# A change to a kernel

A Trainium2 kernel in raw Bass. Each change is traced through the code before it is run; then its result is given, and at the end why.

## The inputs

From the reference program:

~~~python
D_MODEL = 1024
BATCH = 1
SEQ = 256
DEPTH = 1
N_MEM = 256
N_HEADS_A = 8
HEAD_DIM_A = 64
WIDTH_A = N_HEADS_A * HEAD_DIM_A
DILATED_PATTERNS = ((128, 1), (512, 4), (2048, 16))
N_HEADS_B = 8
QK_NOPE_DIM = 64
QK_ROPE_DIM = 32
V_DIM_B = 64
WIDTH_B = N_HEADS_B * V_DIM_B
Q_LORA_RANK = 256
KV_LORA_RANK = 128
ROPE_THETA = 10000.0
MIX_WIDTH = WIDTH_A + WIDTH_B
IN_PROJ_WIDTH = 3 * WIDTH_A + Q_LORA_RANK + KV_LORA_RANK + QK_ROPE_DIM
NUM_BUCKETS = 32
MAX_DISTANCE = 1024
N_HEADS_MEM = 4
HEAD_DIM_MEM = D_MODEL // N_HEADS_MEM
N_EXPERTS = 32
TOP_K = 4
D_EXPERT = D_MODEL
SWIGLU_LIMIT = 7.0
SWIGLU_ALPHA = 1.702
EXPERT_BLOCK = 256
Q_BLOCK = 128
EPS = 1e-6
NEG_INF = -1e30
kernel_name = "hybrid_dilated_mla_moe_encoder"
_drawn_inputs = setup_inputs
def setup_inputs(seed: int = 0) -> dict:
    key = jax.random.key(seed)
    ks = jax.random.split(key, 32)
    f32 = jnp.float32
    L = DEPTH
    def nrm(k, shape, scale):
        return jax.random.normal(k, shape, f32) * scale
    def gain(k, shape):
        return 1.0 + 0.05 * jax.random.normal(k, shape, f32)
    x = nrm(ks[0], (BATCH, SEQ, D_MODEL), 1.0)
    mem = nrm(ks[1], (BATCH, N_MEM, D_MODEL), 1.0)
    positions = (jnp.arange(SEQ, dtype=jnp.int32)[None, :]
                 + jax.random.randint(ks[2], (BATCH, 1), 0, 1024, dtype=jnp.int32))
    return {
        "x": x,
        "mem": mem,
        "positions": positions,
        "g_mix": gain(ks[3], (L, D_MODEL)),
        "w_in": nrm(ks[4], (L, D_MODEL, IN_PROJ_WIDTH), D_MODEL ** -0.5),
        "g_q_a": gain(ks[5], (L, Q_LORA_RANK)),
        "w_q_b": nrm(ks[6], (L, Q_LORA_RANK, N_HEADS_B * (QK_NOPE_DIM + QK_ROPE_DIM)), Q_LORA_RANK ** -0.5),
        "g_kv_a": gain(ks[7], (L, KV_LORA_RANK)),
        "w_kv_b": nrm(ks[8], (L, KV_LORA_RANK, N_HEADS_B * (QK_NOPE_DIM + V_DIM_B)), KV_LORA_RANK ** -0.5),
        "rel_bias": nrm(ks[9], (NUM_BUCKETS, N_HEADS_A), 0.5),
        "g_out_a": gain(ks[10], (L, WIDTH_A)),
        "g_out_b": gain(ks[11], (L, WIDTH_B)),
        "w_o": nrm(ks[12], (L, MIX_WIDTH, D_MODEL), MIX_WIDTH ** -0.5),
        "g_xattn": gain(ks[13], (L, D_MODEL)),
        "g_mem": gain(ks[14], (L, D_MODEL)),
        "w_mq": nrm(ks[15], (L, D_MODEL, D_MODEL), D_MODEL ** -0.5),
        "w_mkv": nrm(ks[16], (L, D_MODEL, 2 * D_MODEL), D_MODEL ** -0.5),
        "w_mo": nrm(ks[17], (L, D_MODEL, D_MODEL), D_MODEL ** -0.5),
        "g_moe": gain(ks[18], (L, D_MODEL)),
        "w_router": nrm(ks[19], (L, D_MODEL, N_EXPERTS), D_MODEL ** -0.5),
        "b_router": nrm(ks[20], (L, N_EXPERTS), 0.01),
        "w_gate_up": nrm(ks[21], (L, N_EXPERTS, D_MODEL, 2 * D_EXPERT), D_MODEL ** -0.5),
        "b_gate_up": nrm(ks[22], (L, N_EXPERTS, 2 * D_EXPERT), 0.02),
        "w_down": nrm(ks[23], (L, N_EXPERTS, D_EXPERT, D_MODEL), D_EXPERT ** -0.5),
        "b_down": nrm(ks[24], (L, N_EXPERTS, D_MODEL), 0.02),
        "g_final": gain(ks[25], (D_MODEL,)),
    }
def setup_inputs(seed=0):
    import zlib
    import numpy as np
    out = dict(_drawn_inputs(seed))
    spreads = {}
    factors = {'g_xattn': 3.959, 'g_mem': 2.746, 'b_gate_up': 6.829, 'b_down': 7.861, 'b_router': 3.597}
    for name, (base, spread) in spreads.items():
        noise = np.random.default_rng([zlib.crc32(name.encode()), seed]).standard_normal(out[name].shape)
        drawn = base * np.exp(spread * noise) if base else spread * noise
        out[name] = __import__('jax').numpy.asarray(drawn.astype(out[name].dtype))
    for name, factor in factors.items():
        out[name] = (out[name] * factor).astype(out[name].dtype)
    return out
~~~

## The kernel

This version passes the check below. Parts that the changes do not touch are left out, as marked.

~~~python
import concourse.bass as bass
from concourse import mybir
from contextlib import ExitStack
import numpy as np
P = 128
D = 1024
SEQ = 256
TT = SEQ // P
KC = D // P
HEADS, DH = 8, 64
WA = HEADS * DH
QL, KVL = 256, 128
ROPE, NOPE = 32, 64
DQB = NOPE + ROPE
ZW = 3 * WA + QL + KVL + ROPE
ZN = ZW // 4
MH, MDH = 4, 256
NB = 32
NE, TOPK = 32, 4
BLK = 64
NOVF = SEQ * TOPK // BLK
NITEM = NE + NOVF
ROWS = 2
# ... lines 24 to 30 stand in the diff
LAST_UP, LAST_DOWN = (NE - 1) * NCH + NGU - 1, NE * NCH - 1
EPS = 1e-6
NORMS = ("x", "mem", "z", "o", "h", "h2", "f")
# ... lines 34 to 42 left out
C_ID = 0
C_UP = C_ID + P
C_IOTA = C_UP + P
C_EXP = C_IOTA + SEQ
# ... lines 47 to 49 left out
C_ITEM = C_MOD + NE
C_END = C_ITEM + NITEM
# ... lines 52 to 57 stand in the diff
    c[:, C_ID:C_ID + P] = np.eye(P)
    for t in range(TT):
# ... lines 60 to 62 left out
    c[:, C_UP:C_UP + P] = p[:, None] < p[None, :]
# ... lines 64 to 70 left out
def encoder_kernel(nc, x, xT, mem, pos, pos_col, posk, consts, log_counts, w_in, w_q_b, w_kv_b, rel_cur, rel_prev, w_o,
# ... lines 72 to 74 left out
    i32, u32 = mybir.dt.int32, mybir.dt.uint32
    ALU = mybir.AluOpType
    ACT = mybir.ActivationFunctionType
    X = mybir.AxisListType.X
    ctx = ExitStack()
    with ctx:
        def sb(name, cols, dt=f32):
# ... lines 82 to 91 stand in the diff
        trig = sb("trig", 6 * 32)
        def region(r, lo, n):
            return ring[:, r * SLOT + lo:r * SLOT + lo + n]
# ... lines 95 to 103 stand in the diff
            return ap.rearrange("p (t d) -> p t d", t=t)
        def slot(j):
            return region(j % NSLOT, 0, SLOT)
        def slot_pair(j):
            return region(j % NSLOT, 0, 2 * SLOT)
# ... lines 109 to 120 left out
        def over(ap, shape):
            return ap.to_broadcast(shape)
        ident = cst[:, C_ID:C_ID + P]
        def win(k, lo=0, n=ZW):
# ... lines 125 to 140 left out
        znT = spl(region(6, 2560, 3 * SEQ), 3)
        rope_t = region(6, 3328, 4 * HEADS * ROPE // 2)
        square_s = spl(region(6, 2560, 2 * SEQ), 2)
        square_sum = spl(region(6, 3072, 2 * SEQ), 2)
        qT_m = spl(region(6, 0, KC * SEQ), KC)
        bgu_raw = region(6, 2048, 2 * D)
# ... lines 147 to 174 stand in the diff
        probT = region(6, 0, 2048).rearrange("p (j g m q) -> p j g m q", j=2, g=2, m=TT)
        warm = prob_area(2816, 256).bitcast(bf16)
# ... lines 177 to 185 stand in the diff
        bank = [quad[:, 512 * i:512 * (i + 1)] for i in range(4)]
        y_banks = ctx.enter_context(nc.psum_tensor("y_banks", [P, 2048], f32))
        bank += [y_banks[:, 512 * i:512 * (i + 1)] for i in range(4)]
# ... lines 189 to 195 stand in the diff
            kvb_ready kT_mm kT_ready v_mm v_ready aT_mm qTa_ready kTa_ready steps_ready bias_mm bias_ev counts_in
            ropek_ready q96_mm q96_ready k96_mm k96_ready s_mm s_read e_ready p_ready pT_mm pT_act pT_vec pv_mm
            oT_ready osq_ready oss_pool ocol_mm ocol_read wo_mm h_ready h_sq
            hT_mm hTs_ready qm_mm qm_ready sm_mm mmax_ready em_ready pm_ready pmT_mm pmT_ready
# ... lines 200 to 206 stand in the diff
        ld_eighth = [ctx.enter_context(nc.semaphore(f"ld_eighth{k}")) for k in range(KC)]
        ld_mkv = [ctx.enter_context(nc.semaphore(f"ld_mkv{k}")) for k in range(KC)]
        ld_tail = {LAST_UP: ld_eighth[0:4], LAST_DOWN: ld_eighth[4:8]}
        ld_slot = [ctx.enter_context(nc.semaphore(f"ld_slot{i}")) for i in range(NSLOT)]
# ... lines 211 to 235 stand in the diff
                    for i, n in enumerate(NORMS)}
        nwt = st(112, 4)
# ... lines 238 to 247 stand in the diff
        WO_BANKS = (0, 1, 2, 3, 6, 4, 5, 7)
        def sums_through(c):
# ... lines 250 to 252 left out
        def _(sp):
            half_row = ZW // 2
            sp.dma_start(work[:, FRONT - G_END:FRONT + SEQ], xT[:, 0:G_END + SEQ]).then_inc(S["ld_first"], 16)
            sp.dma_start(win(0, 0, half_row), w_in[0:P, 0:half_row]).then_inc(ld_eighth[0], 16)
            sp.dma_start(win(0, half_row, ZW - half_row), w_in[0:P, half_row:ZW]).then_inc(S["ld_half"], 16)
            sp.dma_start(nT_flat[:, SEQ:KC // 2 * SEQ], xT[:, G_END + SEQ:G_END + KC // 2 * SEQ]).then_inc(S["ld_xT_lo"], 16)
            sp.dma_start(win(1), w_in[P:2 * P, :]).then_inc(ld_eighth[1], 16)
            sp.dma_start(nT_flat[:, KC // 2 * SEQ:KC * SEQ], xT[:, G_END + KC // 2 * SEQ:]).then_inc(S["ld_xT_hi"], 16)
            for k in range(2, KC):
                sp.dma_start(win(k), w_in[k * P:(k + 1) * P, :]).then_inc(ld_eighth[k], 16)
                if k == 2:
                    for t in range(TT):
                        sp.dma_start(h[:, t, :], x[t * P:(t + 1) * P, :]).then_inc(S["ld_x"], 16)
                if k == 3:
                    sp.dma_start(cst[:, :], consts).then_inc(S["ld_cst"], 16)
                    sp.dma_start(log_m, log_counts).then_inc(S["ld_cst"], 16)
                if k == 4:
                    sp.dma_start(v_mem, mem.rearrange("(t p) d -> p t d", p=P)).then_inc(S["ld_mem"], 16)
            for k in range(KC):
                sp.dma_start(wmkv(k), w_mkv[k * P:(k + 1) * P, :]).then_inc(ld_mkv[k], 16)
                if k == 1:
                    sp.dma_start(wqb, w_q_b.rearrange("(c p) n -> p c n", p=P)).then_inc(S["ld_lora"], 16)
                    sp.dma_start(wkvb, w_kv_b).then_inc(S["ld_lora"], 16)
            wgu = w_gate_up.rearrange("e c p n -> c p e n")
            wdn = w_down.rearrange("e c p n -> c p e n")
            def load_chunk(j):
                e, c = divmod(j, NCH)
                src = wgu[c // 2, :, e, :] if c < NGU else wdn[0, :, e, :]
                sp.dma_start(slot(j), src[:, c % 2 * SLOT:(c % 2 + 1) * SLOT]).then_inc(ld_slot[j % NSLOT], 16)
            def load_quarter(j, q, landed):
                e, c = divmod(j, NCH)
                src = wgu[c // 2, :, e, :] if c < NGU else wdn[0, :, e, :]
                lo = c % 2 * SLOT + q * D
                sp.dma_start(slot(j)[:, q * D:(q + 1) * D], src[:, lo:lo + D]).then_inc(landed, 16)
            sp.wait_ge(S["bias_mm"], 32)
            load_chunk(1)
            sp.wait_ge(S["v_mm"], 4)
            sp.dma_start(wo, w_o.rearrange("(c p) n -> p c n", p=P)).then_inc(S["ld_wo"], 16)
            sp.dma_start(wmq, w_mq.rearrange("(c p) n -> p c n", p=P)).then_inc(S["ld_wmq"], 16)
# ... lines 292 to 298 stand in the diff
            load_chunk(0)
            sp.wait_ge(S["wo_mm"], 8)
# ... lines 301 to 306 stand in the diff
            sp.wait_ge(S["bgu_ready"], 1)
            load_chunk(6)
            sp.wait_ge(S["om_mm"], MH)
            load_chunk(7)
            load_chunk(10)
            sp.wait_ge(S["wm_mm"], 4)
# ... lines 313 to 318 stand in the diff
                e, c = divmod(j - NSLOT, NCH)
                for q in range(4):
                    if q < 3:
                        sp.wait_ge(S["parts_used"], lasts[e] * 6 + (3 * (c // NGU) + q + 1))
                    else:
                        slot_free(j, lasts)
                    load_quarter(j, q, ld_slot[j % NSLOT])
            def slot_free(j, lasts):
                e, c = divmod(j - NSLOT, NCH)
# ... lines 328 to 339 stand in the diff
                        sp.dma_start(slot_pair(j), src).then_inc(ld_slot[j % NSLOT], 16)
                    elif j in QUARTERED:
                        refill_in_quarters(j, lasts)
                    elif j in ld_tail:
                        slot_free(j, lasts)
                        for q in range(4):
                            load_quarter(j, q, ld_tail[j][q])
# ... lines 347 to 354 stand in the diff
                else:
                    sp.wait_ge(S["fin_ready"], (1, None, 2, 3)[i])
                sp.dma_start(out[t * P:(t + 1) * P, n * 512:(n + 1) * 512], h[:, t, n * 512:(n + 1) * 512]).then_inc(S["st_out"], 16)
            sp.wait_ge(S["st_out"], 16 * 4)
        @block.scalar
        def _(act):
            act.wait_ge(S["ld_first"], 16)
            act.dma_start(poscol_i[:, :], pos_col).then_inc(S["ld_small"], 16)
            act.dma_start(posrow_i[:, :], pos.rearrange("(a n) -> a n", a=1).to_broadcast([P, SEQ])).then_inc(S["ld_small"], 16)
            act.dma_start(posk_i[:, :], posk).then_inc(S["ld_small"], 16)
            act.dma_start(relc[:, :], rel_cur).then_inc(S["ld_small"], 16)
            act.dma_start(relp[:, :], rel_prev).then_inc(S["ld_small"], 16)
            act.dma_start(brow, b_router.rearrange("(a n) -> a n", a=1).to_broadcast([P, NE])).then_inc(S["ld_small"], 16)
# ... lines 368 to 373 left out
            for t in range(TT):
                act.wait_ge(S["ld_x"], 32)
# ... lines 376 to 378 left out
            act.wait_ge(S["ld_mem"], 16)
# ... lines 380 to 386 left out
            for i in range(0, 8, 2):
                act.wait_ge(S["z_mm"], i + 1)
                act.activation(z[:, i // 4, (i % 4) * ZN:(i % 4 + 1) * ZN], bank[i][:, 0:ZN], ACT.Copy,
                               scale=stats_of["x"][3][:, i // 4:i // 4 + 1]).then_inc(S["z_act"], 1)
            act.wait_ge(S["z_act"], 4)
            act.wait_ge(S["z_vec"], 4)
            for t in range(TT):
                act.activation(spare[:, t * 512:t * 512 + QL], z[:, t, 3 * WA:3 * WA + QL], ACT.Square,
                               accum_out=stats_of["z"][0][:, t:t + 1]).then_inc(S["z_sq"], 1)
                act.activation(spare[:, t * 512 + QL:t * 512 + QL + KVL], z[:, t, 3 * WA + QL:3 * WA + QL + KVL],
                               ACT.Square, accum_out=stats_of["z"][0][:, 2 + t:3 + t]).then_inc(S["z_sq"], 1)
            root("z", 4)
            def mem_keys(j, b):
                act.wait_ge(S["kT_mm"], j + 1)
                act.activation(kT_mem[:, 2 * j:2 * j + 2, :], spl(bank[b][:, :], 2), ACT.Copy).then_inc(S["kT_ready"], 1)
# ... lines 402 to 408 left out
            for j in range(4):
                act.wait_ge(S["qb_mm"], j + 1)
                t, n = divmod(j, 2)
                act.activation(qb[:, t, n * 384:(n + 1) * 384], bank[j][:, 0:384], ACT.Copy,
                               scale=stats_of["z"][3][:, t:t + 1]).then_inc(S["qb_ready"], 1)
            for j in range(2):
                act.wait_ge(S["aT_mm"], j + 1)
                act.activation(qT_a[:, 2 * j:2 * j + 2, :], spl(bank[j][:, :], 2), ACT.Copy,
                               scale=-DH ** -0.5).then_inc(S["qTa_ready"], 1)
# ... lines 418 to 421 left out
            for j in range(4):
                act.wait_ge(S["q96_mm"], j + 1)
                act.activation(qT96[0:DQB, 2 * j:2 * j + 2, :], spl(bank[j][0:DQB, :], 2), ACT.Copy,
                               scale=DQB ** -0.5).then_inc(S["q96_ready"], 1)
# ... lines 426 to 428 left out
            def exponentials(c):
# ... lines 430 to 432 left out
                for g in range(2):
                    for t in range(TT):
                        u = 4 * c + 2 * g + t
                        src = score[c % NSET][:, g, t, :] if c < 4 else score_banks[:, c % 2, g, t, :]
                        ins = act.activation(score[c % NSET][:, g, t, :], src, ACT.Exp, bias=nmax[:, u:u + 1],
                                             scale=-1.0 if c < 4 else 1.0, accum_out=den[:, u:u + 1])
# ... lines 439 to 469 left out
            for j in range(4):
                act.wait_ge(S["qm_mm"], j + 1)
                act.activation(qT_m[:, 2 * j:2 * j + 2, :], spl(bank[4 + j][:, :], 2), ACT.Copy,
                               scale=MDH ** -0.5).then_inc(S["qm_ready"], 1)
            def mem_transposed(v):
# ... lines 475 to 477 left out
                act.activation(probT_m[:, v % 2, :, :], spl(bank[2 + v % 2][:, :], 2), ACT.Copy).then_inc(S["pmT_ready"], 1)
            def mem_out(v):
                act.wait_ge(S["om_mm"], v + 1)
                act.activation(oT_m[:, 2 * v:2 * v + 2, :], spl(bank[4 + v % 2][:, :], 2), ACT.Copy).then_inc(S["om_ready"], 1)
            act.wait_ge(S["rs_ready"], SCALES["h"])
            for u in range(MH * TT):
# ... lines 484 to 486 left out
                act.activation(prob_m[:, u % NL, :], bank[(0, 1, 6, 7)[u % 4]][:, 0:SEQ], ACT.Exp, bias=nm8[:, u:u + 1],
                               scale=stats_of["h"][3][:, u % TT:u % TT + 1],
# ... lines 489 to 497 left out
            def half_squared(t, n):
                act.wait_ge(S["h2_ready"], 2 * t + n + 1)
                act.activation(square_late[n], h[:, t, n * 512:(n + 1) * 512], ACT.Square, scale=D ** -0.5,
                               accum_out=stats_of["h2"][0][:, 2 * t + n:2 * t + n + 1]).then_inc(S["h2_sq"], 1)
# ... lines 502 to 508 left out
            def gathered_copy(w):
                act.wait_ge(S["gathered"], w + 1)
                act.activation(xg_s, bank[2][:, :], ACT.Copy).then_inc(S["xg_copied"], 1)
            act.wait_ge(S["gate_in"], 1)
            for t in range(TT):
                act.activation(eg[:, t, :], top[:, t, 0:TOPK], ACT.Exp, bias=nmax0[:, t:t + 1],
                               accum_out=esum[:, t:t + 1])
# ... lines 516 to 522 stand in the diff
                act.wait_ge(S["gate_ready"], w + 1)
                act.activation(sig_s, gate_s, ACT.Sigmoid, scale=ALPHA).then_inc(S["sig_ready"], 1)
                gathered_copy(w + 1)
                act.wait_ge(S["hid_mm"], w + 1)
                act.activation(hT, bank[2][:, :], ACT.Copy).then_inc(S["hid_ready"], 1)
                act.wait_ge(S["chunks_used"], w * NCH + NCH)
                act.wait_ge(S["scattered"], w + 1)
                act.activation(o_s, bank[3][:, :], ACT.Copy).then_inc(S["out_copied"], 1)
                act.wait_ge(S["gsel_mm"], w + 1)
                act.activation(gsel, bank[2][:, 0:TT * P], ACT.Copy).then_inc(S["gsel_ready"], 1)
            fetch_table(4, ACT.Sqrt)
            ss, ms, y0, rs = stats_of["f"]
            act.wait_ge(S["y_done"], 1)
            act.activation(spare[:, 0:512], bank[4][:, :], ACT.Square, scale=D ** -0.5,
                           accum_out=ss[:, 0:1]).then_inc(S["f_sq"], 1)
            act.wait_ge(S["y_done"], 2)
            act.activation(spare[:, D:2 * D], y_banks[:, D:2 * D], ACT.Square, scale=D ** -0.5,
                           accum_out=ss[:, 2:3]).then_inc(S["f_sq"], 1)
            root("f", 2)
            act.wait_ge(S["rs_ready"], SCALES["f"])
            act.activation(h[:, 0, 512:D], bank[5][:, :], ACT.Copy, scale=rs[:, 0:1]).then_inc(S["f_scaled"], 1)
        @block.gpsimd
        def _(pool):
            for c in range(NPAIR):
                if c % 4:
                    pool.wait_ge(S["osq_ready"], c + 1)
                    if c % 4 > 1:
                        pool.wait_ge(S["oss_pool"], sums_through(c - 1))
                    pool.tensor_tensor(square_sum[:, c // 4, :], square_sum[:, c // 4, :], square_s[:, c % 2, :],
                                       ALU.add).then_inc(S["oss_pool"], 1)
# ... lines 553 to 559 stand in the diff
        def _(dve):
            links = [0]
            def link(ins):
                links[0] += 1
                ins.then_inc(S["vec_chain"], 1)
                dve.wait_ge(S["vec_chain"], links[0])
            def mean_square(of, n, width):
                ss, ms = stats_of[of][0][:, 0:n], stats_of[of][1][:, 0:n]
                dve.tensor_scalar(ms, ss, 1.0 / width, EPS, ALU.mult, ALU.add).then_inc(S["ms_ready"], 1)
# ... lines 569 to 580 left out
            def gained(dst, mm, ready, col, banks, tiles=range(TT)):
                for i in [2 * t + b for t in tiles for b in range(2)]:
                    t, b = divmod(i, 2)
                    dve.wait_ge(mm, i + 1)
                    with_gain(dst[:, 4 * b:4 * b + 4, t * P:(t + 1) * P], spl(bank[banks[i]][:, :], 4),
                              col + 4 * b, 4, P).then_inc(ready, 1)
            dve.memset(warm, 0.0).then_inc(S["warm_ready"], 1)
            dve.wait_ge(S["ld_first"], 16)
            for k in range(KC):
                if k == 1:
                    dve.wait_ge(S["ld_xT_lo"], 16)
                if k == KC // 2:
                    dve.wait_ge(S["ld_xT_hi"], 16)
# ... lines 594 to 596 left out
            dve.wait_ge(S["ld_cst"], 32)
            dve.wait_ge(S["ld_small"], 96)
# ... lines 599 to 601 left out
            def bucket_steps(half_no):
                n = SEQ // 8
                keys = posk_f[:, half_no * n:(half_no + 1) * n]
                dve.scalar_tensor_tensor(steps[half_no], over(keys.unsqueeze(2), [P, n, SEQ]), cst[:, C_STEP:C_STEP + 1],
                                         over(posrow[:, :].unsqueeze(1), [P, n, SEQ]), ALU.subtract,
                                         ALU.is_ge).then_inc(S["steps_ready"], 1)
# ... lines 608 to 625 left out
            dve.tensor_scalar(red, red, -1.0, float(np.pi / 2), ALU.mult, ALU.add).then_inc(S["trig_in"], 1)
            link(dve.tensor_tensor(relc[:, :], relp[:, :], relc[:, :], ALU.subtract))
            for j in range(3):
                link(dve.tensor_copy(delta[:, :, j], relc[:, :]))
                if j < 2:
                    link(dve.tensor_tensor(relc[:, :], relc[:, :], delta[:, :, j], ALU.subtract))
            link(dve.memset(delta4[:, :], 0.0))
# ... lines 633 to 641 stand in the diff
            rs = refine("mem", 2)
            for t in range(TT):
# ... lines 644 to 655 left out
            dve.tensor_scalar(ms[:, 2:4], ss[:, 2:4], 1.0 / KVL, EPS, ALU.mult, ALU.add).then_inc(S["ms_ready"], 1)
# ... lines 657 to 671 left out
            def rotary():
                dve.wait_ge(S["sin_ready"], 1)
                sin_c, cos_c = trig[:, 0:32], trig[:, 32:64]
                for t in range(TT):
# ... lines 676 to 679 left out
                    for src, nh, base in ((qh, HEADS, NOPE), (kz, 1, 0)):
# ... lines 681 to 691 left out
                        else:
                            full = [P, HEADS, half]
# ... lines 694 to 704 left out
            def add_counts(hf, t):
                dve.wait_ge(S["bias_ev"], 16 * hf + 8 * t + 8)
                part_of = bias[:, t, :, hf * P:(hf + 1) * P]
                lo = t * SEQ + hf * P
# ... lines 709 to 802 left out
            dve.tensor_copy(bgu[64:96, :], bgu_raw[64:96, :]).then_inc(S["bgu_ready"], 1)
# ... lines 804 to 835 left out
            def choose(e, off):
                for t in range(TT):
                    dve.tensor_scalar(pick[:, t, :], cst[:, bass.ds(off + C_IOTA, BLK)], place_e[:, t, bass.ds(e, 1)],
                                      stats_of["h2"][3][:, t:t + 1], ALU.is_equal, ALU.mult).then_inc(S["pick_ready"], 1)
            def choose_bias(e):
                dve.tensor_copy(bsel[0:96, :], over(cst[0:96, bass.ds(e + C_MOD, 1)], [96, BLK])).then_inc(S["bsel_ready"], 1)
            def gathered_out(w, parts=1):
# ... lines 843 to 845 left out
                for i in range(0, 4, m):
                    dve.tensor_tensor(xgT.rearrange("p (c n s) -> p c n s", c=4, n=2)[:, i:i + m, :, :],
                                      bank[3][:, :].rearrange("p (c n s) -> p c n s", c=4, n=2)[:, i:i + m, :, :],
                                      over(halves[:, i:i + m, :].unsqueeze(3), [P, m, 2, BLK]), ALU.mult).then_inc(S["xg_ready"], 1)
# ... lines 850 to 861 left out
            dve.tensor_scalar(nmax0, top[:, :, 0], -1.0, None, ALU.mult).then_inc(S["gate_in"], 1)
# ... lines 863 to 873 left out
            dve.tensor_scalar(first_i, extra[:, 0:1], 1.0, None, ALU.add).then_inc(S["counts_ready"], 1)
# ... lines 875 to 882 left out
            for s in (1, 2, 4, 8, 16):
                dve.tensor_copy(b[:, 0:s], a[:, 0:s])
                link(dve.tensor_tensor(b[:, s:NE], a[:, s:NE], a[:, 0:NE - s], ALU.add))
                a, b = b, a
            ends = a
# ... lines 888 to 899 stand in the diff
            items = dve.value_load(items_i[0:1, :], min_val=NE, max_val=NITEM - 1)
            with dve.Fori(0, items) as w:
                nxt = w + 1
                e_now = dve.value_load(eid_i[0:1, bass.ds(w, 1)], min_val=0, max_val=NE - 1)
                off_now = dve.value_load(off_i[0:1, bass.ds(w, 1)], min_val=0, max_val=SEQ - BLK)
                e_nxt = dve.value_load(eid_i[0:1, bass.ds(nxt, 1)], min_val=0, max_val=NE - 1)
                off_nxt = dve.value_load(off_i[0:1, bass.ds(nxt, 1)], min_val=0, max_val=SEQ - BLK)
                dve.wait_ge(S["gathered"], w + 1)
# ... lines 908 to 918 stand in the diff
                dve.wait_ge(S["gate_ready"], w + 1)
                dve.wait_ge(S["up_ready"], w + 1)
                dve.scalar_tensor_tensor(up_s, up_s, 1.0, gate_s, ALU.add, ALU.mult).then_inc(S["gu_ready"], 1)
                dve.wait_ge(S["sig_ready"], w + 1)
# ... lines 923 to 928 stand in the diff
                                         g_row[:, n * 512:(n + 1) * 512], ALU.mult, ALU.mult).then_inc(S["fin_ready"], 1)
            dve.wait_ge(S["y_done"], 1)
            link(dve.tensor_copy(h[:, 0, 512:D], bank[5][:, :]))
            link(dve.tensor_tensor_reduce(spare[:, 512:D], h[:, 0, 512:D], bank[5][:, :], 1.0 / D, 0.0, ALU.mult, ALU.add,
                                          ss[:, 1:2]))
            dve.wait_ge(S["f_sq"], 1)
            dve.scalar_tensor_tensor(ms[:, 0:1], ss[:, 0:1], EPS, ss[:, 1:2], ALU.add, ALU.add)
            dve.wait_ge(S["f_sq"], 2)
# ... lines 937 to 943 stand in the diff
        @block.tensor
        def _(pe):
            mm = pe.matmul
# ... lines 947 to 956 left out
            pe.wait_ge(S["warm_ready"], 1)
            for i in range(12):
                mm(bank[7][:, :], warm[:, 0:P], warm[:, :], start=True, stop=True)
            for k in range(KC):
                pe.wait_ge(S["xT_ready"], k + 1)
                pe.wait_ge(ld_eighth[k], 16)
                for t, n in ([(t, n) for n in range(4) for t in range(TT)] if k == 0 else
                             [(t, n) for t in range(TT) for n in range(4)]):
                    if k == 0 and (t, n) == (0, 2):
                        pe.wait_ge(S["ld_half"], 16)
# ... lines 967 to 970 left out
            pe.wait_ge(S["ld_cst"], 32)
# ... lines 972 to 1284 left out
            def scatter(tiles=range(TT), last=False):
                for t in tiles:
                    for n in range(2):
                        lo = n * BLK
# ... lines 1289 to 1291 left out
            def biases(w):
                pe.wait_ge(S["bsel_ready"], w + 1)
                for n in range(4):
                    lo = n % 2 * BLK
                    mm(bank[n // 2][lo:lo + BLK, :], bsel[0:96, :], bgu[0:96, n * 512:(n + 1) * 512], start=True, stop=False)
            def chunk_in(j):
                if pair_second(j):
                    j -= 1
                if j not in ld_tail:
                    pe.wait_ge(ld_slot[j % NSLOT], 16 * (loads_before(j) + pieces(j)))
# ... lines 1302 to 1304 left out
            def item(w, j):
                pe.wait_ge(S["xg_ready"], w + 1)
                for k in range(KC):
                    if k == 2:
                        pe.wait_ge(S["xg_ready"], w + 2)
                    if k % ROWS == 0:
                        chunk_in(j + k // ROWS)
                    for n in range(4):
                        if n % 2 == 0:
                            quarter_in(j + k // ROWS, k % ROWS * 2 + n // 2)
                        lo = n % 2 * BLK
# ... lines 1316 to 1322 left out
                pe.wait_ge(S["pick_ready"], w * TT + 2 * TT)
# ... lines 1324 to 1327 left out
                pe.wait_ge(S["hmid_ready"], w + 1)
                for c in range(4):
# ... lines 1330 to 1337 stand in the diff
                    quarter_in(j + NGU + f // (2 * ROWS), f % (2 * ROWS))
                    lhs = hT[:, f % 4 * P + f // 4 * BLK:f % 4 * P + f // 4 * BLK + BLK]
                    for n in range(2):
                        ins = mm(bank[3][n * BLK:(n + 1) * BLK, :], lhs,
# ... lines 1342 to 1346 left out
                pe.wait_ge(S["gtok_ready"], w + 1)
# ... lines 1348 to 1362 left out
            pe.wait_ge(S["gtT_ready"], 1)
            with pe.Fori(0, first) as w:
                item(w, 0)
            def down_biases():
                pe.wait_ge(S["gtT_ready"], 1)
# ... lines 1368 to 1376 stand in the diff
                    down_biases()
                with pe.Fori(end_of(e - 1), end_of(e)) as w:
                    item(w, e * NCH)
# ... lines 1380 to 1403 left out
    ins = {
        "x": np.asarray(x)[0], "xT": np.concatenate([gains, by_column(np.asarray(x)[0])], axis=1), "mem": np.asarray(mem)[0], "pos": pos, "pos_col": pos.reshape(TT, P).T,
        "posk": np.repeat(pos.reshape(SEQ // 4, 4).T, NB, axis=0),
        "consts": consts, "log_counts": log_counts,
        "w_in": w_in[0], "w_q_b": w_q_b[0], "w_kv_b": w_kv_b[0],
        "rel_cur": np.tile(rel_cur, (P // NB, 1)), "rel_prev": np.tile(rel_prev, (P // NB, 1)),
# ... lines 1410 to 1423 left out
~~~

## The check

Each version is built for the chip and then run in the instruction-level simulator with its race detector on. The run must end, and the outputs must be finite and agree with the reference within bounds. A version can fail by a data race, a semaphore race, a deadlock, NaN or inf, wrong values, a read of memory that it has not written, or a refusal by the build. The simulator fills memory that was never written with NaN and refuses most reads of bytes that still belong to an earlier tile.

## Change 1, to the kernel above

~~~diff
--- before.py
+++ after.py
@@ -24,7 +24,7 @@
 SLOT = ROWS * 2048
 NGU, NDN = KC // ROWS, KC // (2 * ROWS)
 NCH = NGU + NDN
-NSLOT = 11
+NSLOT = 12
 LEAD = 2
 PAIRED = range(7, 27)
 QUARTERED = (NSLOT, NSLOT + NGU, NSLOT + NCH)
@@ -52,6 +52,7 @@
 G_MIX, G_X, G_MEM, G_MOE, G_OUT, G_QA, G_KVA = 0, 8, 16, 24, 32, 40, 42
 G_END = 43
 FRONT = 64
+EXTRA = 512
 def shape_constants():
     c, logm = np.zeros((P, C_END), np.float32), np.zeros((P, TT * SEQ), np.float32)
     p = np.arange(P)
@@ -82,10 +83,10 @@
             return ctx.enter_context(nc.sbuf_tensor(name, [P, cols], dt))
         ring = sb("ring", NSLOT * SLOT)
         h = sb("h", TT * D)[:, :].rearrange("p (t d) -> p t d", t=TT)
-        work = sb("work", FRONT + 2048 + 4096 + 2048)
+        work = sb("work", FRONT + 2048 + 2048 + EXTRA)
         cst = sb("cst", C_END)
         gain = work[:, FRONT - G_END:FRONT]
-        ones_bf = sb("ones_bf", P, bf16)
+        ones_bf = cst[:, C_UP:C_UP + P // 2].bitcast(bf16)
         up_bf = sb("up_bf", P, bf16)
         stat = sb("stat", 218)
         one = sb("one", 1)
@@ -95,9 +96,11 @@
         def col_area(lo, n):
             return work[:, FRONT + 0 + lo:FRONT + 0 + lo + n]
         def pair_area(lo, n):
+            return region(11, lo, n)
+        def turn_area(lo, n):
             return work[:, FRONT + 2048 + lo:FRONT + 2048 + lo + n]
-        def turn_area(lo, n):
-            return work[:, FRONT + 6144 + lo:FRONT + 6144 + lo + n]
+        def extra_area(lo, n):
+            return work[:, FRONT + 4096 + lo:FRONT + 4096 + lo + n]
         def prob_area(lo, n):
             return region(7, lo, n)
         def spl(ap, t):
@@ -147,28 +150,29 @@
         nT_flat = col_area(0, KC * SEQ)
         nT = spl(nT_flat, KC)
         oT = oT_m = nT
-        xgT = col_area(0, 512)
-        hT = col_area(512, 512)
+        xgT = gate_s = col_area(0, 512)
+        hT = sig_s = col_area(512, 512)
         o_s = col_area(1024, 512)
-        gsel = col_area(1536, TT * P)
-        gtok = col_area(1792, TT * P).rearrange("p (t n s) -> p t n s", t=TT, n=2)
+        xg_s = col_area(1536, 512)
+        gtok = col_area(1536, TT * P).rearrange("p (t n s) -> p t n s", t=TT, n=2)
+        ge_ends = col_area(1536, 16 * NE).rearrange("p (i e) -> p i e", e=NE)
         steps = [a.bitcast(bf16).rearrange("p (k q) -> p k q", q=SEQ) for a in (pair_area(0, 4096), region(1, 0, 4096))]
         qT96 = spl(pair_area(0, HEADS * SEQ), HEADS)
         kT96 = spl(pair_area(2048, HEADS * SEQ), HEADS)
-        gate_s, up_s, sig_s, xg_s = (pair_area(512 * i, 512) for i in range(4))
-        h_s = up_s
-        ge_ends = spl(pair_area(0, NITEM * NE), NITEM)
-        bgu = pair_area(2048, D).bitcast(bf16)
-        bdn = pair_area(3072, D)
-        g_row = pair_area(3072, D)
+        up_s = h_s = extra_area(0, 512)
+        bgu = turn_area(0, D).bitcast(bf16)
+        bdn = turn_area(0, D)[96:96 + NE, :]
+        g_row = region(NE * NCH % NSLOT, 0, D)
         spare = turn_area(0, TT * D)
         qT_a = spl(turn_area(0, 4 * SEQ), 4)
         kT_a = spl(turn_area(1024, 4 * SEQ), 4)
         hT_s = spl(spare, KC)
-        rt = turn_area(0, 1664)
-        pick = spl(turn_area(1280, TT * BLK), TT)
-        bsel = turn_area(1728, BLK // 2).bitcast(bf16)
-        gT = turn_area(1760, SEQ)
+        rt = extra_area(0, EXTRA)
+        kept = turn_area(D, 292)
+        pick = spl(turn_area(1316, TT * BLK), TT)
+        bsel = turn_area(1444, BLK // 2).bitcast(bf16)
+        gT = turn_area(1476, SEQ)[96:96 + NE, :]
+        gsel = turn_area(1732, TT * P)
         NL = 4
         NPAIR, NSET = HEADS, 3
         score = [prob_area(i * 1024, 1024).rearrange("p (g t k) -> p g t k", g=2, t=TT) for i in range(NSET)]
@@ -177,9 +181,9 @@
         square_early = prob_area(0, TT * D)
         prob_m = spl(prob_area(0, NL * SEQ), NL)
         probT_m = prob_area(1024, 2 * TT * SEQ).rearrange("p (j m q) -> p j m q", j=2, m=TT)
-        h3T = [a.rearrange("p (k q) -> p k q", q=P) for a in (pair_area(0, D), turn_area(D, D))]
-        square_late = pair_area(D, 512), turn_area(512, 512)
-        wr = spl(pair_area(1536, KC * NE), KC)
+        h3T = [spl(pair_area(t * D, D), KC) for t in range(TT)]
+        square_late = pair_area(2 * D, 512), pair_area(2 * D + 512, 512)
+        wr = spl(pair_area(3 * D, KC * NE), KC)
         log_m = prob_area(3072, TT * SEQ)
         posrow, posrow_i = prob_area(3584, SEQ), prob_area(3840, SEQ).bitcast(i32)
         quad = ctx.enter_context(nc.psum_tensor("quad", [P, 2048], f32))
@@ -189,7 +193,7 @@
         score_banks = quad[:, :].rearrange("p (j g t k) -> p j g t k", j=2, g=2, t=TT)
         names = """
             ends_ready ms_ready root_ready rs_ready
-            warm_ready ld_x ld_first ld_xT_lo ld_xT_hi ld_half ld_mem ld_cst ld_small ld_lora ld_wo ld_wmq ld_wmo ld_wr ld_late ld_row st_out
+            warm_ready ld_x ld_first ld_xT_lo ld_xT_hi ld_half ld_mem ld_cst ld_small ld_lora ld_wo ld_wmq ld_wmo ld_wr ld_late st_out
             vec_chain
             x_sq xT_ready z_mm z_act z_vec mem_sq memn_ready mT_mm mT_ready
             trig_in sin_ready ones_ready zT_mm zT_ready z_sq qb_mm qb_ready kvb_mm
@@ -200,7 +204,7 @@
             om_mm om_ready wm_mm h2_ready h2_sq h3T_mm h3T_ready rt_mm
             xg_copied xgT_mm mask_ready rank_mm gate_in gate_e gates_ready gtT_mm gtT_ready counts_ready
             chunks_used parts_used gathered xg_ready scattered hid_mm hid_ready out_copied gsel_mm gsel_ready
-            pick_ready bsel_ready gtok_ready gate_ready sig_ready up_ready gu_ready hmid_ready bgu_ready down_biased
+            pick_ready bsel_ready gtok_ready gate_ready sig_ready up_ready gu_ready hmid_ready bgu_ready
             y_done f_sq f_scaled fin_pool fin_ready
         """.split()
         S = {n: ctx.enter_context(nc.semaphore(n)) for n in names}
@@ -211,25 +215,22 @@
         def rt2(lo, n):
             return rt[:, lo:lo + TT * n].rearrange("p (t n) -> p t n", t=TT)
         lg = rt2(0, NE)
-        top = rt2(64, 8)
-        topi = rt[:, 80:96].bitcast(u32).rearrange("p (t n) -> p t n", t=TT)
-        eg = rt2(112, TOPK)
-        oh = [rt[:, 128 + i * TOPK * NE:128 + (i + 1) * TOPK * NE].rearrange("p (j e) -> p j e", j=TOPK)
+        small = turn_area(1988, 47)
+        top = spl(small[:, 0:16], TT)
+        topi = spl(small[:, 16:32].bitcast(u32), TT)
+        eg = spl(small[:, 32:40], TT)
+        nmax0, esum, ersum, total_f = small[:, 40:42], small[:, 42:44], small[:, 44:46], small[:, 46:47]
+        mask_bf = rt[:, 64:64 + NE].bitcast(bf16).rearrange("p (t n) -> p t n", t=TT)
+        unset = rt2(96, NE)
+        ex = rt2(160, NE)
+        oh = [rt[:, 224 + i * TOPK * NE:224 + (i + 1) * TOPK * NE].rearrange("p (j e) -> p j e", j=TOPK)
               for i in range(TT)]
-        mask_bf = rt[:, 448:448 + NE].bitcast(bf16).rearrange("p (t n) -> p t n", t=TT)
-        unset = rt2(480, NE)
-        place_e = rt2(544, NE)
-        gates_e = rt2(608, NE)
-        ex = rt2(672, NE)
-        cnt, extra, cum, cum2 = (rt[:, 736 + 32 * i:736 + 32 * (i + 1)] for i in range(4))
-        eid_f, beg_f = rt[:, 864:864 + NITEM], rt[:, 912:912 + NITEM]
-        eid_i, off_i = rt[:, 960:960 + NITEM].bitcast(i32), rt[:, 1008:1008 + NITEM].bitcast(i32)
-        last_i = rt[:, 1056:1056 + NE].bitcast(i32)
-        end_i = rt[:, 1096:1096 + NE].bitcast(i32)
-        first_i = rt[:, 1128:1129].bitcast(i32)
-        last0_i = rt[:, 1129:1130].bitcast(i32)
-        total_f, items_i = rt[:, 1088:1089], rt[:, 1089:1090].bitcast(i32)
-        nmax0, esum, ersum = rt[:, 1090:1092], rt[:, 1092:1094], rt[:, 1094:1096]
+        cnt, extra, cum, cum2 = (rt[:, 224 + 32 * i:224 + 32 * (i + 1)] for i in range(4))
+        eid_f, beg_f = rt[:, 352:352 + NITEM], rt[:, 400:400 + NITEM]
+        place_e, gates_e = (spl(kept[:, i * TT * NE:(i + 1) * TT * NE], TT) for i in range(2))
+        eid_i, off_i = kept[:, 128:128 + NITEM].bitcast(i32), kept[:, 176:176 + NITEM].bitcast(i32)
+        last_i, end_i = kept[:, 224:224 + NE].bitcast(i32), kept[:, 256:256 + NE].bitcast(i32)
+        first_i, last0_i, items_i = (kept[:, 288 + i:289 + i].bitcast(i32) for i in range(3))
         def st(lo, n):
             return stat[:, lo:lo + n]
         stats_of = {n: (st(16 * i, 4), st(16 * i + 4, 4), st(16 * i + 8, 4), st(16 * i + 12, 4))
@@ -238,10 +239,10 @@
         NU = 2 * HEADS * TT
         nmax, den, rden = st(116, NU), st(148, NU), st(180, NU)
         brow = trig[:, 160:192]
-        poscol, poscol_i = sb("poscol", TT), sb("poscol_i", TT, i32)
-        posk_i, posk_f = sb("posk_i", SEQ // 4, i32), sb("posk_f", SEQ // 4)
-        relc, relp = sb("relc", HEADS), sb("relp", HEADS)
-        delta = sb("delta", HEADS * 3, bf16)[:, :].rearrange("p (h s) -> p h s", s=3)
+        poscol, poscol_i = region(6, 3888, TT), region(6, 3890, TT).bitcast(i32)
+        relc, relp = region(6, 3892, HEADS), region(6, 3900, HEADS)
+        delta = region(6, 3908, HEADS * 3 // 2).bitcast(bf16).rearrange("p (h s) -> p h s", s=3)
+        posk_i, posk_f = region(6, 3920, SEQ // 4).bitcast(i32), region(6, 3984, SEQ // 4)
         delta4 = region(6, 3840, 2 * HEADS * 3).bitcast(bf16)
         nm8, dn8, mark = work[:, 0:8], work[:, 8:16], work[:, 16:20]
         rd8 = sb("rd8", 8)
@@ -292,7 +293,6 @@
             sp.wait_ge(S["pv_mm"], NPAIR)
             sp.dma_start(wmo, w_mo.rearrange("(c p) n -> p c n", p=P)).then_inc(S["ld_wmo"], 16)
             sp.dma_start(wr, w_router.rearrange("(c p) n -> p c n", p=P)).then_inc(S["ld_wr"], 16)
-            sp.dma_start(bdn[0:NE, :], b_down).then_inc(S["ld_late"], 16)
             sp.wait_ge(S["ocol_mm"], 1)
             for j in range(3):
                 sp.dma_start(bgu_raw[NE * j:NE * (j + 1), :], b_gate_up).then_inc(S["ld_late"], 16)
@@ -301,6 +301,7 @@
             load_chunk(2)
             load_chunk(3)
             sp.wait_ge(S["qm_mm"], 4)
+            sp.dma_start(bdn, b_down).then_inc(S["ld_late"], 16)
             load_chunk(4)
             load_chunk(5)
             sp.wait_ge(S["sm_mm"], MH * TT)
@@ -313,6 +314,9 @@
             load_chunk(8)
             sp.wait_ge(S["wm_mm"], 5)
             load_chunk(9)
+            sp.wait_ge(S["rt_mm"], 2)
+            sp.wait_ge(S["h2_sq"], 4)
+            load_chunk(11)
             def last_of(e):
                 return sp.value_load(last_i[0:1, e:e + 1], min_val=0, max_val=NITEM - 1)
             def refill_in_quarters(j, lasts):
@@ -328,12 +332,12 @@
                 sp.wait_ge(S["chunks_used"], lasts[e] * NCH + (c + 1))
             sp.wait_ge(S["counts_ready"], 1)
             lasts = {0: sp.value_load(last0_i[0:1, :], min_val=0, max_val=NITEM - 1)}
-            for e in range(1, NE):
-                if e == LEAD:
+            for e in range(LEAD, NE):
+                if e == LEAD + 1:
                     sp.wait_ge(S["ends_ready"], 1)
-                if e >= LEAD:
-                    lasts = {e - 2: lasts[e - 2], e - 1: last_of(e - 1)}
-                for j in range(max(e * NCH, NSLOT), (e + 1) * NCH):
+                if e > LEAD:
+                    lasts = {e - LEAD: last_of(e - LEAD)}
+                for j in range(e * NCH, (e + 1) * NCH):
                     if pair_first(j):
                         slot_free(j + 1, lasts)
                         src = wgu[j % NCH // 2, :, e, :] if j % NCH < NGU else wdn[0, :, e, :]
@@ -347,8 +351,8 @@
                     elif not pair_second(j):
                         slot_free(j, lasts)
                         load_chunk(j)
-            sp.wait_ge(S["down_biased"], 1)
-            sp.dma_start(g_row, g_final.rearrange("(a n) -> a n", a=1).to_broadcast([P, D])).then_inc(S["ld_row"], 16)
+            slot_free(NE * NCH, {NE - LEAD: last_of(NE - LEAD)})
+            sp.dma_start(g_row, g_final.rearrange("(a n) -> a n", a=1).to_broadcast([P, D])).then_inc(S["ld_wr"], 16)
             for i, (t, n) in enumerate(((1, 0), (0, 1), (1, 1), (0, 0))):
                 if (t, n) == (0, 1):
                     sp.wait_ge(S["fin_pool"], 1)
@@ -516,7 +520,7 @@
                 act.activation(ex[:, t, :], lg[:, t, :], ACT.Exp, bias=nmax0[:, t:t + 1]).then_inc(S["gate_e"], 1)
             gathered_copy(0)
             act.wait_ge(S["gtT_mm"], 1)
-            act.activation(gT[0:NE, :], bank[2][0:NE, 0:SEQ], ACT.Copy).then_inc(S["gtT_ready"], 1)
+            act.activation(gT, bank[2][0:NE, 0:SEQ], ACT.Copy).then_inc(S["gtT_ready"], 1)
             act.wait_ge(S["counts_ready"], 1)
             items = act.value_load(items_i[0:1, :], min_val=NE, max_val=NITEM - 1)
             with act.Fori(0, items) as w:
@@ -553,7 +557,7 @@
             pool.wait_ge(S["wm_mm"], 5)
             pool.memset(o_s, 0.0).then_inc(S["out_copied"], 1)
             pool.memset(gsel, 0.0).then_inc(S["gsel_ready"], 1)
-            pool.wait_ge(S["ld_row"], 16)
+            pool.wait_ge(S["ld_wr"], 32)
             pool.wait_ge(S["f_scaled"], 1)
             pool.tensor_tensor(h[:, 0, 512:D], h[:, 0, 512:D], g_row[:, 512:D], ALU.mult).then_inc(S["fin_pool"], 1)
         @block.vector
@@ -633,9 +637,9 @@
             for g in range(4):
                 link(dve.tensor_copy(delta4[NB * g:NB * (g + 1), 24 * g:24 * (g + 1)],
                                      delta[NB * g:NB * (g + 1), :, :].rearrange("p h s -> p (h s)")))
-            link(dve.memset(ones_bf[:, :], 1.0))
             link(dve.memset(one[:, :], 1.0))
-            dve.tensor_copy(up_bf[:, :], cst[:, C_UP:C_UP + P]).then_inc(S["ones_ready"], 1)
+            link(dve.tensor_copy(up_bf[:, :], cst[:, C_UP:C_UP + P]))
+            dve.memset(ones_bf, 1.0).then_inc(S["ones_ready"], 1)
             bucket_steps(0)
             dve.wait_ge(S["mem_sq"], 2)
             mean_square("mem", 2, D)
@@ -888,12 +892,13 @@
             dve.tensor_copy(end_i, ends)
             dve.tensor_scalar(last_i, ends, -1.0, None, ALU.add).then_inc(S["ends_ready"], 1)
             item = cst[:, C_ITEM:C_ITEM + NITEM]
-            full = [P, NITEM, NE]
-            link(dve.tensor_tensor(ge_ends, over(item.unsqueeze(2), full), over(ends.unsqueeze(1), full), ALU.is_ge))
-            link(dve.tensor_reduce(eid_f, ge_ends, X, ALU.add))
+            full = [P, 16, NE]
+            for i in range(0, NITEM, 16):
+                link(dve.tensor_tensor(ge_ends, over(item[:, i:i + 16].unsqueeze(2), full), over(ends.unsqueeze(1), full), ALU.is_ge))
+                link(dve.tensor_reduce(eid_f[:, i:i + 16], ge_ends, X, ALU.add))
+                link(dve.tensor_tensor(ge_ends, ge_ends, over(ends.unsqueeze(1), full), ALU.mult))
+                link(dve.tensor_reduce(beg_f[:, i:i + 16], ge_ends, X, ALU.max))
             dve.tensor_scalar(eid_i, eid_f, float(NE - 1), None, ALU.min)
-            link(dve.tensor_tensor(ge_ends, ge_ends, over(ends.unsqueeze(1), full), ALU.mult))
-            link(dve.tensor_reduce(beg_f, ge_ends, X, ALU.max))
             link(dve.tensor_tensor(beg_f, item, beg_f, ALU.subtract))
             link(dve.tensor_scalar(off_i, beg_f, float(BLK), None, ALU.mult))
             dve.wait_ge(S["counts_ready"], 1)
@@ -908,11 +913,6 @@
                 choose(e_nxt, off_nxt)
                 dve.wait_ge(S["chunks_used"], w * NCH + 1)
                 choose_bias(e_nxt)
-                for t in range(TT):
-                    ins = dve.tensor_scalar(gtok[:, t, :, :], over(cst[:, bass.ds(off_now + C_IOTA, BLK)].unsqueeze(1), [P, 2, BLK]),
-                                            place_e[:, t, bass.ds(e_now, 1)], gates_e[:, t, bass.ds(e_now, 1)], ALU.is_equal,
-                                            ALU.mult)
-                ins.then_inc(S["gtok_ready"], 1)
                 dve.wait_ge(S["chunks_used"], w * NCH + NGU)
                 dve.tensor_scalar(gate_s, bank[0][:, :], LIMIT, None, ALU.min).then_inc(S["gate_ready"], 1)
                 dve.tensor_scalar(up_s, bank[1][:, :], LIMIT, -LIMIT, ALU.min, ALU.max).then_inc(S["up_ready"], 1)
@@ -923,6 +923,11 @@
                 dve.wait_ge(S["gu_ready"], w + 1)
                 dve.tensor_tensor(h_s, up_s, sig_s, ALU.mult).then_inc(S["hmid_ready"], 1)
                 gathered_out(nxt)
+                for t in range(TT):
+                    ins = dve.tensor_scalar(gtok[:, t, :, :], over(cst[:, bass.ds(off_now + C_IOTA, BLK)].unsqueeze(1), [P, 2, BLK]),
+                                            place_e[:, t, bass.ds(e_now, 1)], gates_e[:, t, bass.ds(e_now, 1)], ALU.is_equal,
+                                            ALU.mult)
+                ins.then_inc(S["gtok_ready"], 1)
             ss, ms, y0, rs = stats_of["f"]
             def out_scaled(t, n):
                 dve.scalar_tensor_tensor(h[:, t, n * 512:(n + 1) * 512], bank[4 + 2 * t + n][:, :], rs[:, t:t + 1],
@@ -937,7 +942,7 @@
             dve.tensor_scalar(ms[:, 1:2], ss[:, 2:3], EPS, None, ALU.add).then_inc(S["ms_ready"], 1)
             rs = refine("f", 2)
             dve.tensor_copy(mark[:, 0:1], rs[:, 0:1]).then_inc(S["rs_ready"], 1)
-            dve.wait_ge(S["ld_row"], 16)
+            dve.wait_ge(S["ld_wr"], 32)
             out_scaled(1, 0)
             out_scaled(1, 1)
             out_scaled(0, 0)
@@ -1330,8 +1335,8 @@
                     ins = pe.transpose(bank[2][:, c * P:(c + 1) * P], h_s[:, c * P:(c + 1) * P], ident)
                 ins.then_inc(S["hid_mm"], 1)
                 biases(w + 1)
+                pe.wait_ge(S["xg_ready"], w + 3)
                 pe.wait_ge(S["hid_ready"], w + 1)
-                pe.wait_ge(S["xg_ready"], w + 3)
                 for f in range(KC):
                     if f % (2 * ROWS) == 0:
                         chunk_in(j + NGU + f // (2 * ROWS))
@@ -1368,9 +1373,8 @@
                 pe.wait_ge(S["ld_late"], 64)
                 for t in range(TT):
                     for n in range(2):
-                        ins = mm(bank[4 + 2 * t + n][:, :], gT[0:NE, t * P:(t + 1) * P], bdn[0:NE, n * 512:(n + 1) * 512],
+                        ins = mm(bank[4 + 2 * t + n][:, :], gT[:, t * P:(t + 1) * P], bdn[:, n * 512:(n + 1) * 512],
                                  start=False, stop=False, skip_group_check=True)
-                ins.then_inc(S["down_biased"], 1)
             pe.wait_ge(S["ends_ready"], 1)
             for e in range(1, NE):
                 if e == NE // 2:
~~~

### Trace

1. Hunks in order.
   - NSLOT 11→12; QUARTERED becomes (12, 16, 18).
   - EXTRA=512. `work` shrinks to 64+2048+2048+512 words; `ones_bf` becomes an alias of `cst[:, C_UP:C_UP+64]`.
   - `pair_area` becomes `region(11)`; `turn_area` moves; `extra_area` is new.
   - Aliases: xgT=gate_s, hT=sig_s, xg_s=gtok=ge_ends, up_s=h_s over `rt`. `bgu`/`bdn`/`gsel` move into `turn_area`, `gT`/`pick`/`bsel` move inside it; `g_row` into slot 0.
   - h3T, square_late and wr move inside region 11.
   - `ld_row` and `down_biased` are removed. `rt` is re-laid with new `kept` and `small`. poscol, posk, relc, relp and delta move into region 6.
   - sp: the `bdn` load moves after `qm_mm`; load_chunk(11) is added; the `lasts` loop changes; the `g_row` load is gated by slot_free.
   - act: `gT` write. pool: `ld_wr` 32. dve: ones/up order, ge_ends in thirds, gtok after gathered_out, `ld_wr` 32. pe: two waits swapped, partitions 96..127 for `gT`/`bdn`.

2. Space. Ring: +16384 bytes. `work`: 8256→4672 words, −14336. Removed tensors: ones_bf 256, poscol pair 16, posk pair 512, relc/relp 64, delta 48, together 896. Net +1152. The printed large parts are 196608+18688+8192 (h)+872 (stat)+768 (trig)+256 (up_bf)=225384, against 229376 active bytes. `cst` has a left-out size, so the total cannot be closed.

3. Ring arithmetic. NCH=6, so 12 slots hold two experts. Initial loads are chunks 1, 0, 2..5, 6, 7, 10, 8, 9, 11: all twelve. Loop at e=2: j=12..17 frees chunks 0..5 of expert 0 with `lasts={0:...}`. At e=3, after `ends_ready`, `lasts={1: last_of(1)}` for chunks 6..11. At e=31, `lasts={29}` for 174..179. Each key matches `divmod(j - NSLOT, NCH)`. The quartered 12, 16, 18 give (0,0), (0,4), (1,0), which the `3 * (c // NGU)` formula covers. `slot_pair` at an even j starts at an even slot, so it never runs past slot 11. `loads_before` and `pair_first` are left out.

4. Region 11. Does load_chunk(11) cross live data? h3T takes 0..2047, square_late 2048..3071, wr 3072..3327. The waits `rt_mm` 2 and `h2_sq` 4 come first and cover the router matmuls and the squares. The wr DMA follows `pv_mm` NPAIR, after the score matmuls that read qT96/kT96. Closed.

5. Region 6. delta4 ends at 3888; poscol 3888, poscol_i 3890, relc 3892, relp 3900, delta 3908..3919, posk_i 3920, posk_f 3984..4047. These are disjoint. bgu_raw (2048..4095) lands after `ocol_mm`, long after bias and rotary. Where `win(k)` lies is left out, but delta4 already sat at 3840 in this region.

6. `turn_area`: bgu/bdn 0..1023 on partitions 0..95 and 96..127, kept 1024..1315, pick 1316..1443, bsel 1444..1475, gT 1476..1731, gsel 1732..1987, small 1988..2034. These are disjoint. bdn after `qm_mm` 4 follows the reads of hT_s. The bgu copies' wait is left out; one on `ld_late` at 64 would include bdn and so `qm_mm`. Is a 32-row matmul at partition 96 legal? The Trainium skill (TensorE) lists row positions 0/32/64/96, and `gT` and `bdn` both start at 96. ACT writing partitions 96..127 from PSUM 0..31 starts on quadrants. Closed.

7. `rt`: lg 0..63, mask 64..95, unset 96..159, ex 160..223, oh 224..479, then cnt..cum2 224..351, eid_f 352..399, beg_f 400..447. The overlay on oh is within dve; some of its lines are left out. up_s overwrites `rt` only inside the loop, when place_e, gates_e and the indices are safe in `kept`.

8. Loop aliases at w=0. gate_s over xgT: dve waits `chunks_used` ≥ 4, so all gate/up matmuls have read xgT. gathered_out(1) rewrites xgT after `sig_ready` ≥ 1, so act has read gate_s. hT over sig_s: act writes after `hid_mm` 1, which follows `hmid_ready` and dve's read of sig_s. At w=1 sig_s is written after act has waited `chunks_used` ≥ 6, so pe has read hT. gtok over xg_s: dve writes after gathered_out(1), whose source bank 3 is filled by pe's transposes of xg_s; its wait is left out. Act rewrites xg_s at w=1 after its wait on `gsel_mm` 1, past pe's read of gtok. The last trip has the same pattern.

9. Does moving gtok deadlock? pe waits `gtok_ready` w+1 after the down matmuls, and dve reaches gtok once the pe transposes that precede `hmid_ready` are done. The swapped waits `xg_ready` w+3 and `hid_ready` do not gate each other's producers. No cycle.

10. ge_ends over xg_s before the loop: gathered_out for item 0 must have run before the loop, and the printed tail from `end_i` to the loop has no such call, so it precedes ge_ends. The three passes of 16 cover NITEM=48, each step linked.

11. `ones_bf`: up_bf is copied under `link`, then the memset increments `ones_ready`; both are ready at that signal. `ld_wr` 32 needs both loads, and the second is issued after `chunks_used` from items that follow the router, so no wait at 16 can be met by it.

12. `g_row`: slot 0. 192−12=180, expert 30 chunk 0; expert 31 uses slots 6..11. The slot is correct. The call is `slot_free(NE * NCH, {NE - LEAD: last_of(NE - LEAD)})`, which does a new `value_load` of `last_i[0:1, 30:31]` after the load loop. Who overwrites last_i? It lies at kept 224..255, i.e. `turn_area` 1248..1279. `spare = turn_area(0, TT * D)`, and act writes `spare[:, D:2 * D]`, columns 1024..2047, after `y_done` 2. That covers last_i.

13. Is this read ordered before that write? sp's last operations beforehand are the four `load_quarter` DMAs of chunk 191. pe waits on their landing, finishes the items and raises `y_done`; act then writes. This chain leaves sp at the DMA issue, before the `value_load`. What sp signals after the read is only `ld_wr` (through the g_row DMA), awaited by pool and dve, neither of which act awaits before that write. So nothing orders the sp read before the act write.

14. Did the old order have this? The old loop read last_of(30) at the top of e=31, before issuing chunks 186..191, so pe's data wait covered it. The new loop reads only last_of(29) there. dve's reads of eid_i/off_i precede its `gtok_ready`, pe's end_of precedes its own `y_done`, and act's items load is its own. Only the sp read is open. By timing it normally comes first, so values would be right, but no semaphore says so.

15. Weighing. Ring counts, aliases and loop order close where printed. The one open fault is the unordered pair in steps 12 and 13: sp's late `last_of(30)` against act's square into `spare[:, D:2*D]`. It is unordered on every schedule and is a race if register loads count as SBUF reads for the detector. Smaller risks are the unseen space total and left-out waits. The forecast is a data race, with passing possible if the detector does not follow register loads.

Verdict before the run: it fails with a data race (chance of passing: 36 in 100).

### Result

The version failed with a data race.

~~~text
RaceCondition: Single-core race (core 0)
WRITE(work) without proper synchronization with prior op READ(work) which is SP_sequencer instruction #398, but this WRITE is only synchronized with SP_sequencer instructions through #397.
Prior Instruction I-949 :  SP TensorLoad out=[R[SP_tmp_load_work_948]] in=[dt.int32@work_set+3390:[[4672, 1], [1, 1]]] 
Current Instruction I-1269 : ACT Activation wait:S[y_done]>=2 out=[dt.float32@work_set+3136:[[4672, 128], [1, 1024]], dt.float32@stat_set+98:[[218, 128], [1, 1]]] in=[dt.float32@y_banks_set+1024:[[2048, 128], [1, 1024]], 0, 0.03125, 0] func=ActivationFunctionType.Square  update:S[f_sq]++1
~~~

## Trying a fix

Steps 12 to 14 found this fault. SP TensorLoad #398, offset 3390 (64 + 2048 + 1248 + 30), is last_i[30]; ACT I-1269 writes 1024 words from 3136 behind y_done 2. Synchronization stops at #397, so the load must precede chunk loads that pe awaits.

~~~diff
--- before.py
+++ after.py
@@ -338,4 +338,6 @@
                 if e > LEAD:
                     lasts = {e - LEAD: last_of(e - LEAD)}
+                if e == NE - 1:
+                    lasts[NE - LEAD] = last_of(NE - LEAD)
                 for j in range(e * NCH, (e + 1) * NCH):
                     if pair_first(j):
@@ -352,5 +354,5 @@
                         slot_free(j, lasts)
                         load_chunk(j)
-            slot_free(NE * NCH, {NE - LEAD: last_of(NE - LEAD)})
+            slot_free(NE * NCH, lasts)
             sp.dma_start(g_row, g_final.rearrange("(a n) -> a n", a=1).to_broadcast([P, D])).then_inc(S["ld_wr"], 16)
             for i, (t, n) in enumerate(((1, 0), (0, 1), (1, 1), (0, 0))):
~~~

The read of last_i[30] now precedes the DMAs of chunks 186 to 191. Their landings are awaited by pe before y_done, which orders the read before the act write. Key 30 serves slot_free(192), whose count is unchanged. One more register stays live in the last pass, as two did before the change. No memory is added. The main risk is a second fault behind left-out lines. Chance of passing: 84 in 100.

The patched version passed the check.

The run confirms that reading `last_of(NE - LEAD)` before chunks 186 to 191 orders it ahead of the late square, and no second fault showed; the patched version was not run on a chip. The patch cures the fault with no added wait. It gives up nothing of the layout: one more wait value is held through the last pass. That pe awaits these landings before `y_done` rests partly on left-out lines. No other printed place needs mending.

## Why change 1 failed

The rule comes from the message and the Trainium skill's overview: engines synchronise only through semaphores. Before the change `last_of(30)` ran at the top of e=31, so the landing of the chunks issued after it covered the read, although the square already lay over `last_i`. On a chip the load would likely come long before the write, but nothing guarantees it; a late one would give a wrong wait value (not run).

The trace in hindsight. Steps 12 to 14 decided it, and they hold: the late read, the square over its word, and the old place of the read.

The message settles step 15's doubt about "if register loads count as SBUF reads": a TensorLoad is listed as a READ. The open total of step 2 is settled too, since the build reached simulation. The patched version, differing only in where SP reads `last_of(30)`, clears the other aliases for this check.

Steps 3, 6, 7, 8 and 9 rested partly on left-out lines, and step 13 on the unprinted `quarter_in`. Step 10 inferred the place of the first gathering from the printed tail. Step 13's "only `ld_wr`" leaves out `st_out`, which the output DMAs raise after the read; the printed code has only sp wait on it, so the missing order stands.

To carry over. When a register load is moved behind the DMA issues whose landing had ordered it, check that some later signal from that engine reaches whoever overwrites the bytes before that write. Scratch that overlaps index tables at the kernel's end is one place to look.
